# A change to a kernel

A Trainium2 kernel in raw Bass for eight cores. Each change is traced through the code before it is run; then its result is given, and at the end why.

## The inputs

From the reference program:

~~~python
D_MODEL = 1024
BATCH = 8
SEQ = 2048
DEPTH = 1
GRID_W = 64
CTX_LEN = 256
HEAD_DIM = 128
N_Q_HEADS = D_MODEL // HEAD_DIM
N_KV_HEADS = N_Q_HEADS // 4
GQA_GROUP = N_Q_HEADS // N_KV_HEADS
Q_WIDTH = N_Q_HEADS * HEAD_DIM
KV_WIDTH = N_KV_HEADS * HEAD_DIM
FOURIER_GROUP = 128
N_FOURIER_GROUPS = 4
FOURIER_WIDTH = N_FOURIER_GROUPS * FOURIER_GROUP
N_BRANCHES = 2
IN_WIDTH = Q_WIDTH + 2 * KV_WIDTH + FOURIER_WIDTH + N_BRANCHES * D_MODEL
D_FF = 2816
Q_BLOCK = 128
AXIS_ROPE_DIM = HEAD_DIM // 2
ROPE_THETA = 10000.0
EPS = 1e-6
N_MOD = 9
ATTN_SCALE = HEAD_DIM ** -0.5
kernel_name = 'hybrid_gqa_fourier_macaron_dit_layer'
def setup_inputs(seed: int = 0) -> dict:
    key = jax.random.key(seed)
    ks = jax.random.split(key, 20)
    L = DEPTH
    def w(k, shape, fan_in):
        return jax.random.normal(k, shape, jnp.float32) * fan_in ** -0.5
    def gain(k, shape):
        return 1.0 + 0.05 * jax.random.normal(k, shape, jnp.float32)
    return {
        'x': jax.random.normal(ks[0], (BATCH, SEQ, D_MODEL), jnp.float32),
        'c': jax.random.normal(ks[1], (BATCH, D_MODEL), jnp.float32),
        'ctx': jax.random.normal(ks[2], (BATCH, CTX_LEN, D_MODEL), jnp.float32),
        'c_ctx': jax.random.normal(ks[3], (D_MODEL,), jnp.float32),
        'w_ada': w(ks[4], (L, D_MODEL, N_MOD * D_MODEL), D_MODEL),
        'b_ada': 0.02 * jax.random.normal(ks[5], (L, N_MOD * D_MODEL), jnp.float32),
        'norm_ffn1': gain(ks[6], (L, D_MODEL)),
        'w_ffn1_in': w(ks[7], (L, D_MODEL, 2 * D_FF), D_MODEL),
        'w_ffn1_out': w(ks[8], (L, D_FF, D_MODEL), D_FF),
        'norm_mix': gain(ks[9], (L, D_MODEL)),
        'w_in': w(ks[10], (L, D_MODEL, IN_WIDTH), D_MODEL),
        'q_norm': gain(ks[11], (L, HEAD_DIM)),
        'k_norm': gain(ks[12], (L, HEAD_DIM)),
        'w_attn_branch': w(ks[13], (L, Q_WIDTH, D_MODEL), Q_WIDTH),
        'w_fourier_branch': w(ks[14], (L, FOURIER_WIDTH, D_MODEL), FOURIER_WIDTH),
        'w_out': w(ks[15], (L, D_MODEL, D_MODEL), D_MODEL),
        'norm_ffn2': gain(ks[16], (L, D_MODEL)),
        'w_ffn2_in': w(ks[17], (L, D_MODEL, 2 * D_FF), D_MODEL),
        'w_ffn2_out': w(ks[18], (L, D_FF, D_MODEL), D_FF),
    }
~~~

## The kernel

This version passes the check below. Parts that the changes do not touch are left out, as marked.

~~~python
import os
import numpy as np
import ml_dtypes
from contextlib import ExitStack
import concourse.bass as bass
import concourse.mybir as mybir
from concourse.bass_utils import run_bass_kernel_spmd
F32 = mybir.dt.float32
BF16 = mybir.dt.bfloat16
AF = mybir.ActivationFunctionType
ALU = mybir.AluOpType
D = 1024
SEQ = 2048
CTX = 256
# ... lines 15 to 22 left out
C_ONES, C_RPERM, C_CSC, C_COS, C_SIN, C_CS2, C_SGN, C_END = 0, 128, 256, 512, 2560, 4608, 4864, 5376
# ... lines 24 to 31 left out
def inherit(new, old):
    toks = []
    for b in old:
        if b.w is not None:
            toks.append(b.w)
# ... lines 37 to 43 left out
class Prog:
# ... lines 45 to 54 left out
    def _collect(self, eng, reads, writes, extra):
# ... lines 56 to 72 left out
        for k, v in need.items():
# ... lines 74 to 78 left out
            out.append((k, v))
        return out
    def _commit(self, tok, reads, writes):
# ... lines 82 to 84 left out
        for b in reads:
            b.r.append(tok)
    def op(self, eng, fn, reads=(), writes=(), extra=()):
        waits = self._collect(eng, reads, writes, extra)
        self.cnt[eng] += 1
        tok = (eng, self.cnt[eng])
        sems = self.sems
        def run(e, waits=waits, fn=fn, eng=eng):
            for k, v in waits:
                e.wait_ge(sems[k], v)
            ins = fn(e)
            ins.then_inc(sems[eng], 1)
        self.q[eng].append(run)
        self._commit(tok, reads, writes)
        return tok
    def dma(self, eng, fn, buf, reads=(), writes=None, n=1):
# ... lines 101 to 103 left out
        if buf.dsem is None:
            buf.dsem = ("d", self.n_dsem)
            self.n_dsem += 1
            self.semkeys.append(buf.dsem)
            self.dbufs.append(buf)
# ... lines 109 to 116 left out
        self.q[eng].append(run)
        self._commit(tok, reads, writes)
        return tok
    def wait(self, eng, toks):
# ... lines 121 to 127 left out
        self.q[eng].append(run)
# ... lines 129 to 133 left out
    def build(self, stack):
# ... lines 135 to 141 left out
        def _(e):
# ... lines 143 to 145 left out
        def _(e):
# ... lines 147 to 149 left out
        def _(e):
# ... lines 151 to 153 left out
        def _(e):
# ... lines 155 to 157 left out
        def _(e):
            for c in q["sp"]:
                c(e)
class WStream:
    def __init__(self, P, slots):
        self.P = P
# ... lines 164 to 166 left out
    def request(self, src, nel=2048):
        h = {"src": src, "nel": nel, "slot": None}
        self.pending.append(h)
        self._pump()
        return h
    def _pump(self):
        while self.pending and self.free:
# ... lines 174 to 179 left out
            src = h["src"]
            h["tok"] = self.P.dma("pool", lambda e, view=view, src=src: [e.dma_start(out=view, in_=src, max_dma_last_dim=8192)], buf)
# ... lines 182 to 184 left out
    def done(self, h):
        if not any(h["slot"] is s for s in self.retired):
            self.free.append(h["slot"])
        self._pump()
# ... lines 189 to 198 left out
class Spread:
    def __init__(self, thunks, points):
        self.th = list(thunks)
        self.n = len(self.th)
        self.points = points
        self.at = 0
        self.done = 0
    def pop(self):
        self.at += 1
        want = min(self.n, -(-self.n * self.at // self.points))
        while self.done < want:
            self.th[self.done]()
            self.done += 1
    def drain(self):
        while self.done < self.n:
            self.th[self.done]()
            self.done += 1
def kv(ap, c):
    return ap.rearrange("p (k c) -> p k c", c=c)
def build_program(stage=9):
# ... lines 219 to 223 left out
    cbf_d = dt("cbf", [128, C_END], BF16, kind="ExternalInput").ap()
# ... lines 225 to 235 left out
    hs_d = dt("hs", [4, 128, NCH * 512], BF16, kind="Internal").ap()
    qs_d = dt("qs", [3, 128, NCH * 512], BF16, kind="Internal").ap()
    with ExitStack() as st:
        P = Prog(nc)
        sb = lambda name, shape, dtype: st.enter_context(nc.sbuf_tensor(name, shape, dtype))
# ... lines 241 to 244 left out
        tmpf = sb("tmpf", [128, 8, 512], F32)
        tbf = sb("tbf", [128, 4, 512], BF16)
        cbf = sb("cbf_sb", [128, C_END], BF16)
# ... lines 248 to 256 left out
        ps = [st.enter_context(nc.psum_tensor("ps%d" % i, [128, 512], F32)) for i in range(8)]
        ps_b = [Buf("ps%d" % i) for i in range(8)]
        tmpf_b = [Buf("tmpf%d" % i) for i in range(8)]
# ... lines 260 to 263 left out
        cbf_b, trig_b, vecs_b, csb_b, eps_b = (Buf("cbf"), Buf("trig"), Buf("vecs"), Buf("csb"), Buf("eps"))
        mods_b = [Buf("mods%d" % i) for i in range(3)]
        cols_b = [Buf("cols%d" % i) for i in range(16)]
        ones_bf = cbf[:, C_ONES:C_ONES + 128]
        rperm_bf = cbf[:, C_RPERM:C_RPERM + 128]
        csc_bf = cbf[:, C_CSC:C_CSC + 256]
        cs2_bf = cbf[:, C_CS2:C_CS2 + 256]
        sgn_bf = cbf[0:1, C_SGN:C_SGN + 512]
        cos_bf = cbf[:, C_COS:C_COS + 2048]
        sin_bf = cbf[:, C_SIN:C_SIN + 2048]
        W = WStream(P, ring_slots)
        xring = [(arena[:, 22528 + i * 2048:22528 + (i + 1) * 2048], Buf("xring%d" % i)) for i in range(4)]
        if stage >= 2:
            W.free.extend(xring)
        P.dma("sp", lambda e: [e.dma_start(out=vecs[:], in_=vecs_d)], vecs_b)
        xld_b = [[Buf("xld%d_%d" % (t, i)) for i in range(2)] for t in range(5)]
        def load_x(t, eng="sp"):
            for i in range(2):
                if t < 4:
                    src = x_d[t].rearrange("p (k n) -> p k n", n=512)[:, 4 * i:4 * i + 4, :]
                    dst = xT[:, 4 * i:4 * i + 4, t * 512:(t + 1) * 512]
                    bufs = [xT_b[m][t] for m in range(4 * i, 4 * i + 4)]
                else:
                    src = ctx_d.rearrange("p (k n) -> p k n", n=CTX)[:, 4 * i:4 * i + 4, :]
                    dst = cxT[:, 4 * i:4 * i + 4, :]
                    bufs = cxT_b[4 * i:4 * i + 4]
                P.dma(eng, lambda e, src=src, dst=dst: [e.dma_start(out=dst, in_=src)], xld_b[t][i], writes=bufs)
        load_x(0)
        P.dma("sp", lambda e: [e.dma_start(out=cbf[:, 0:C_COS], in_=cbf_d[:, 0:C_COS])], cbf_b)
# ... lines 293 to 296 left out
        def ada_request(t):
            ada_req[t] = W.request(w_ada_d[t])
# ... lines 299 to 305 left out
        def derive(dst, r, isc, vnorm, mb):
            P.op("dve", lambda e: e.scalar_tensor_tensor(out=cols[:, dst, :], in0=mcol(r, isc), scalar=1.0,
                                                          in1=vecs[:, vnorm:vnorm + 8], op0=ALU.add, op1=ALU.mult),
                 reads=[mb, vecs_b], writes=[cols_b[dst]])
        def cpy(dst, r, i, mul, mb):
            P.op("dve", lambda e: e.tensor_scalar(out=cols[:, dst, :], in0=mcol(r, i), scalar1=float(mul), scalar2=None,
                                                   op0=ALU.mult), reads=[mb], writes=[cols_b[dst]])
        def ada_tile(t):
            wv, wb = W.use(ada_req[t])
            wv3 = kv(wv, 256)
            def mm(e, t=t, wv3=wv3):
                for j in range(2):
                    ch = t * 2 + j
                    for k in range(8):
                        ins = e.matmul(ps[7][:, 2 * ch:2 * ch + 2], wv3[:, k, j * 128:(j + 1) * 128], csb[:, k, :],
                                       start=(k == 0), stop=(k == 7))
                return ins
            P.op("pe", mm, reads=[wb, csb_b], writes=[ps_b[7]])
            W.done(ada_req[t])
        ADA_PARTS = {"0a": (0, 16), "0b": (16, 24), "1": (24, 48), "2": (48, 72)}
        mods_pb = {k: Buf("mods" + k) for k in ADA_PARTS}
        def ada_finish(part):
            c0, c1 = ADA_PARTS[part]
            mb = mods_pb[part]
            for r in range(2):
                P.op("dve", lambda e, r=r: e.tensor_tensor(out=mods[:, r, c0:c1],
                                                            in0=ps[7][:, 2 * c0:2 * c1].rearrange("p (c r) -> p c r", r=2)[:, :, r],
                                                            in1=vecs[:, V_BADA + c0:V_BADA + c1], op=ALU.add),
# ... lines 334 to 356 left out
        def mh_thunks(xsl, xbufs, ntok, ia, ish, hsl, hbufs, statbank, sqs=None, ts=(0, 1, 2, 3), sq_eng="act", affs=("pool",)):
# ... lines 358 to 360 left out
            t_ln, t_r = ts[0], ts[1]
            def A(m):
                sq, sq_b = sqs[m % ns]
                sq = sq[:, 0:ntok]
                if sq_eng == "act":
                    P.op("act", lambda e: e.activation(out=sq, in_=xsl(m), func=AF.Square), reads=[xbufs[m]], writes=[sq_b])
                else:
                    P.op(sq_eng, lambda e: e.tensor_tensor(out=sq, in0=xsl(m), in1=xsl(m), op=ALU.mult), reads=[xbufs[m]],
                         writes=[sq_b])
            def B(m):
                sq, sq_b = sqs[m % ns]
                sq = sq[:, 0:ntok]
                P.op("pe", lambda e: e.matmul(ps[statbank][:, 0:ntok], ones_bf, sq, start=(m == 0), stop=(m == 7)),
                     reads=[sq_b, cbf_b], writes=[ps_b[statbank]])
            def lnexp():
                P.op("act", lambda e: e.activation(out=tmpf[:, t_ln, 0:ntok], in_=ps[statbank][:, 0:ntok], func=AF.Ln,
                                                   bias=epsc[:, 0:1], scale=1.0 / D),
                     reads=[ps_b[statbank], eps_b], writes=[tmpf_b[t_ln]])
# ... lines 379 to 385 stand in the diff
                if aff == "act":
                    P.op("act", lambda e: e.activation(out=hsl(m), in_=tmpf[:, tt, 0:ntok], func=AF.Identity,
                                                       bias=cols[:, ish, m:m + 1], scale=cols[:, ia, m:m + 1]),
                         reads=[tmpf_b[tt], cols_b[ia], cols_b[ish]], writes=[hbufs[m]])
                else:
                    P.op(aff, lambda e: e.tensor_scalar(out=hsl(m), in0=tmpf[:, tt, 0:ntok], scalar1=cols[:, ia, m:m + 1],
                                                        scalar2=cols[:, ish, m:m + 1], op0=ALU.mult, op1=ALU.add),
                         reads=[tmpf_b[tt], cols_b[ia], cols_b[ish]], writes=[hbufs[m]])
            th = [lambda m=m: A(m) for m in range(ns)]
            for m in range(NCH):
                if m + ns < NCH:
                    th.append(lambda m=m: (B(m), A(m + ns)))
                else:
                    th.append(lambda m=m: B(m))
            th.append(lnexp)
            for m in range(NCH):
                th.append(lambda m=m: pair(m))
            return th
        def lat_block(t):
            return dict(xsl=lambda m, t=t: xT[:, m, t * 512:(t + 1) * 512], xb=[xT_b[m][t] for m in range(NCH)], ntok=512)
        ctx_block = dict(xsl=lambda m: cxT[:, m, :], xb=cxT_b, ntok=256)
        GROUPS = [(0, 2), (2, 2), (10, 1), (4, 2), (6, 2), (8, 2)]
        def ffn_requests(wi_d, wo_d, gi):
            t0, nt = GROUPS[gi]
            hg, hu = [], []
            for i in range(nt):
                hg.append(W.request(wi_d[t0 + i]))
                hu.append(W.request(wi_d[11 + t0 + i]))
            return hg, hu, [W.request(wo_d[t0 + i]) for i in range(nt)]
        def ffn_prepare(blocks, offs):
            for bi, b in enumerate(blocks):
                b["h"] = arena[:, offs[bi]:offs[bi] + NCH * b["ntok"]].rearrange("p (k n) -> p k n", n=b["ntok"])
                b["hb"] = [Buf("hT%d_%d" % (bi, m)) for m in range(NCH)]
# ... lines 419 to 425 stand in the diff
                last_side=None):
            tiles = {0: pre}
            def ada_req4():
                got = []
                if with_ada:
                    for _ in range(4):
                        if ada_pending:
                            t = ada_pending.pop(0)
                            ada_request(t)
                            got.append(t)
# ... lines 436 to 449 left out
            for gi, (t0, nt) in enumerate(GROUPS):
# ... lines 451 to 453 left out
                if gi == 0 and not blocks[0].get("built"):
                    if first_block is not None:
                        first_block()
                    else:
                        for th in ffn_mh_thunks(blocks, 0):
                            th()
                if last and last_start is not None:
                    last_start()
                wg = [W.use(h) for h in hg]
                wu = [W.use(h) for h in hu]
                wo = [W.use(h) for h in ho]
                def ffn_in_unit(b, pa, jj, between, wg=wg, wu=wu):
# ... lines 466 to 485 left out
                    P.op("act", lambda e: e.activation(out=tmpf[:, sg, 0:n], in_=ps[pg][:, 0:n], func=AF.Silu),
                         reads=[ps_b[pg]], writes=[tmpf_b[sg]])
                    P.op("dve", lambda e: e.tensor_tensor(out=act[pa][:, jj, 0:n], in0=ps[pu][:, 0:n], in1=tmpf[:, sg, 0:n],
                                                          op=ALU.mult),
                         reads=[ps_b[pu], tmpf_b[sg]], writes=[act_b[pa][jj]])
                    between()
                def ffn_out_thunks(b, pa, wo=wo, cg=cg, after_m=None):
                    n = b["ntok"]
                    def one(m):
# ... lines 495 to 502 left out
                        P.op("dve", lambda e: e.scalar_tensor_tensor(out=b["xsl"](m), in0=ps[po][:, 0:n],
                                                                     scalar=cols[:, b["ig"], m:m + 1], in1=b["xsl"](m),
                                                                     op0=ALU.mult, op1=ALU.add),
                             reads=[ps_b[po], cols_b[b["ig"]], b["xb"][m]], writes=[b["xb"][m]])
# ... lines 507 to 509 left out
                for bi, b in enumerate(blocks):
# ... lines 511 to 526 left out
                    for h in carry_w:
                        W.done(h)
# ... lines 529 to 537 left out
                for h in hg + hu:
                    W.done(h)
                carry_w = ho
                ada_now = ada_req4()
                if gi + 2 < len(GROUPS):
                    if gi + 3 == len(GROUPS) and not W.pending:
                        W.prefer(xring)
                    tiles[gi + 2] = ffn_requests(wi_d, wo_d, gi + 2)
            def finish():
                for h in carry_w:
                    W.done(h)
# ... lines 549 to 551 left out
        for t in ORDER1:
# ... lines 553 to 556 left out
            blocks.append(b)
        ffn_prepare(blocks, [0, 4096, 6144, 10240, 14336])
        pre = ffn_requests(w1i_d, w1o_d, 0)
        def first_block():
            b = blocks[0]
            xr = [arena[:, 18432 + i * 1024:18432 + (i + 1) * 1024].bitcast(F32) for i in range(4)]
            xr += [arena[:, 30720 + i * 1024:30720 + (i + 1) * 1024].bitcast(F32) for i in range(4)]
            xr_b = [Buf("xr%d" % i) for i in range(8)]
# ... lines 565 to 572 stand in the diff
                dst = b["h"][:, m, :]
                if m in (1, 5):
                    P.op("act", lambda e, m=m, dst=dst: e.activation(out=dst, in_=xr[m], func=AF.Identity,
                                                                      bias=cols[:, 1, m:m + 1], scale=cols[:, 0, m:m + 1]),
                         reads=[xr_b[m], cols_b[0], cols_b[1]], writes=[b["hb"][m]])
                else:
                    P.op("pool" if m == 3 else "dve",
                         lambda e, m=m, dst=dst: e.tensor_scalar(out=dst, in0=xr[m], scalar1=cols[:, 0, m:m + 1],
                                                                 scalar2=cols[:, 1, m:m + 1], op0=ALU.mult, op1=ALU.add),
                         reads=[xr_b[m], cols_b[0], cols_b[1]], writes=[b["hb"][m]])
        def load_next(bi):
            if bi < 5:
                P.wait("sp", [("pe", P.cnt["pe"])])
                load_x(ORDER1[bi])
                if bi == 4:
                    P.dma("sp", lambda e: [e.dma_start(out=cbf[:, C_COS:C_END], in_=cbf_d[:, C_COS:C_END])], trig_b)
# ... lines 589 to 599 left out
            b = lat_block(t) if t < 4 else dict(ctx_block)
            b.update(ia=3, ish=4) if t < 4 else b.update(ia=12, ish=13)
            return b
        def p1_mh(t, **kw):
# ... lines 604 to 610 stand in the diff
                p1w[nm] = W.request(win_d[i])
        def ffn1_last_side(bi):
            if bi == 2:
                inherit(hA_b, ffn1_blocks[0]["hb"])
# ... lines 615 to 628 left out
        fA = arena[:, 18432:26632].rearrange("p (g n) -> p g n", n=2050)
        UW = arena[:, 26632:34824].rearrange("p (g b n) -> p g b n", b=8, n=256)
        kT_b = [[Buf("kT%d_%d" % (h, t)) for t in range(5)] for h in range(2)]
        V_b = [Buf("V%d" % s) for s in range(18)]
        f_b = [[Buf("f%d_%d" % (g, t)) for t in range(5)] for g in range(4)]
        UW_b = [[Buf("UW%d_%d" % (g, i)) for i in range(4)] for g in range(4)]
        yf_b = [[Buf("yf%d_%d" % (g, t)) for t in range(4)] for g in range(4)]
        flat = lambda x: [z for y in x for z in (flat(y) if isinstance(y, list) else [y])]
        inherit(flat(kT_b), ffn1_blocks[2]["hb"] + ffn1_blocks[3]["hb"])
        inherit(V_b, ffn1_blocks[3]["hb"] + ffn1_blocks[4]["hb"])
# ... lines 639 to 644 stand in the diff
        qst_b = [Buf("qst%d" % i) for i in range(4)]
        pt_b = [Buf("pt2_%d" % i) for i in range(2)]
        sq_pt = [(pt2[:, i, :], pt_b[i]) for i in range(2)]
# ... lines 648 to 655 stand in the diff
            par, pb = hcnt[0] % 2, hcnt[0] % 3
            hcnt[0] += 1
            qn, qn_b = qns[pb][0][:, 0:n], qns[pb][1]
            sq, sq_b = tbf[:, 2 + par, 0:n], tbf_b[2 + par]
            rv, rv_b = tmpf[:, par, 0:n], tmpf_b[par]
            qc, qc_b = tmpf[:, 2 + par, 0:n], tmpf_b[2 + par]
            rs, rs_b = tmpf[:, 4, 0:n], tmpf_b[4]
            def mm(e):
                for k in range(8):
                    ins = e.matmul(ps[pb][:, 0:n], w3[:, k, co:co + 128], hh[:, k, :], start=(k == 0), stop=(k == 7))
                return ins
            P.op("pe", mm, reads=[w_b] + hh_b, writes=[ps_b[pb]])
            P.op("act", lambda e: e.activation(out=sq, in_=ps[pb][:, 0:n], func=AF.Square), reads=[ps_b[pb]], writes=[sq_b])
            def norm():
                P.op("pe", lambda e: e.matmul(ps[3][:, 0:n], ones_bf, sq, start=True, stop=True),
                     reads=[sq_b, cbf_b], writes=[ps_b[3]])
# ... lines 672 to 675 left out
                P.op("dve", lambda e: e.scalar_tensor_tensor(out=o, in0=ps[pb][:, 0:n], scalar=vecs[:, vgain:vgain + 1], in1=rv,
                                                             op0=ALU.mult, op1=ALU.mult),
                     reads=[ps_b[pb], vecs_b, rv_b], writes=[o_b])
            def cosm():
                if t < 4:
                    P.op("pool", lambda e: e.tensor_tensor(out=qc, in0=qn, in1=cos_bf[:, t * 512:t * 512 + n], op=ALU.mult),
                         reads=[qn_b, trig_b], writes=[qc_b])
            def rope():
                if t < 4:
                    P.op("pe", lambda e: e.matmul(ps[6][:, 0:n], rperm_bf, qn, start=True, stop=True),
                         reads=[qn_b, cbf_b], writes=[ps_b[6]])
                    P.op("dve", lambda e: e.tensor_tensor(out=rs, in0=ps[6][:, 0:n], in1=sin_bf[:, t * 512:t * 512 + n],
# ... lines 688 to 693 stand in the diff
            hh, hh_b = P1[t]
            key0 = 0 if t == 4 else 256 + t * 512
            kb = 0 if t == 4 else t + 1
            class _W3(dict):
                def __missing__(self, nm):
                    self[nm] = kv(W.use(p1w[nm])[0], 256)
                    return self[nm]
            class _Wb(dict):
                def __missing__(self, nm):
                    self[nm] = W.use(p1w[nm])[1]
                    return self[nm]
            w3, wb = _W3(), _Wb()
            def v_unit(i):
                s = key0 // 128 + i
                pv = light_bank()
                def mmv(e):
                    for k in range(8):
                        ins = e.matmul(ps[pv][:, 0:256], hh[:, k, i * 128:(i + 1) * 128], w3["v"][:, k, :],
                                       start=(k == 0), stop=(k == 7))
                    return ins
                P.op("pe", mmv, reads=[wb["v"]] + hh_b, writes=[ps_b[pv]])
                P.op("dve", lambda e: e.tensor_copy(out=Vt[:, s, :], in_=ps[pv][:, 0:256]), reads=[ps_b[pv]], writes=[V_b[s]])
            def f_unit(g):
                pf = light_bank()
                nm = "f%d" % (g // 2)
                co = (g % 2) * 128
                def mmf(e):
                    for k in range(8):
                        ins = e.matmul(ps[pf][:, 0:512], w3[nm][:, k, co:co + 128], hh[:, k, :], start=(k == 0), stop=(k == 7))
                    return ins
                P.op("pe", mmf, reads=[wb[nm]] + hh_b, writes=[ps_b[pf]])
                fo = (fA[:, g, 0:512], fA[:, g, 512:1024], fA[:, g, 2048:1536:-1], fA[:, g, 1536:1024:-1])[t]
                P.op("act", lambda e: e.copy(out=fo, in_=ps[pf][:, 0:512]), reads=[ps_b[pf]], writes=[f_b[g][t]])
            def rel(*names):
                if last:
                    for nm in names:
# ... lines 730 to 740 stand in the diff
                heads = 10
            sp = Spread(side, max(1, 2 * heads - 4))
            for u in range(heads):
                if u < 2:
                    post = p1_head(b, t, hh, hh_b, w3["k"], wb["k"], u * 128, V_KN, kT[:, u, key0:key0 + n], kT_b[u][kb])
                    fin = None
                else:
                    h = u - 2
                    nm = "q%d" % (h // 2)
                    post = p1_head(b, t, hh, hh_b, w3[nm], wb[nm], (h % 2) * 128, V_QN, qstage[:, h, :], cxT_b[h])
# ... lines 751 to 758 left out
                for f in sched[u]:
                    f()
                sp.pop()
                if u == 1:
                    rel("k")
                if u == 3:
                    rel("f0", "f1")
                if u == 7:
                    rel("v")
                if u >= 3 and u % 2 == 1:
                    rel("q%d" % ((u - 3) // 2))
# ... lines 770 to 788 left out
        def h_store(t):
            hh, hh_b = P1[t]
            P.dma("sp", lambda e: [e.dma_start(out=hs_d[t], in_=hh)], hs_b[t], reads=hh_b)
        h_store(0)
        def f1_end():
            f1_done()
# ... lines 795 to 800 stand in the diff
            b = p1_block(t)
            h, hb = P1[t]
            return mh_thunks(b["xsl"], b["xb"], b["ntok"], b["ia"], b["ish"], lambda m: h[:, m, :], hb, 7, sqs=sq_pt,
                             ts=(5, 5, 6, 7), sq_eng="pool")
        p1_run(1, p1_mh2(2), False)
        h_store(2)
        inherit(flat(UW_b), hC_b)
        p1_run(2, p1_mh2(3), False)
# ... lines 809 to 816 stand in the diff
        for i in range(4):
            for j in range(4):
                p2req[i]["mid"].append((W.request(win_d[8 + j]), W.request(win_d[12 + j]), W.request(wfb_d[j], 1024),
                                        W.request(wab_d[j])))
            p2req[i]["o"] = [W.request(wo_d[j]) for j in range(4)]
        inherit(flat(yf_b), hA_b + hB_b)
        sd = [arena[:, 18432 + i * 1026:18432 + (i + 1) * 1026].bitcast(F32) for i in range(4)]
        sd_b = [Buf("sd%d" % i) for i in range(4)]
        u1k = tmpf[0:1, 2, 0:256].bitcast(BF16)
        u1k_b = tmpf_b[2]
        alt_bf = cbf[:, C_CSC + 64:C_CSC + 65]
# ... lines 828 to 858 stand in the diff
                        ins = e.matmul(ps[6][0:1, g * 128:(g + 1) * 128], fA[:, g, 2048:2049], csc_bf[:, 0:128], start=True, stop=True)
# ... lines 860 to 868 stand in the diff
                for i in range(4):
                    c = 512 if i < 2 else 0
                    P.op("dve", lambda e, i=i, c=c: e.memset(sd[i][:, c:c + 1], 0.0), writes=[sd_b[i]])
            th.append(zero)
            def seq(g, bank, odd, sin):
                def part(c):
                    def f():
                        bufs, tl = [], []
                        for a in (2 * c, 2 * c + 1):
                            kt = 4 * odd + a
                            wv, wb_ = W.use(tab_req[kt // 2])
                            tl.append((a, wv[:, (kt % 2) * 1024 + sin * 512:(kt % 2) * 1024 + sin * 512 + 512], UW[:, g, kt, :]))
                            bufs += [wb_, UW_b[g][kt // 2]]
                        def mm(e):
                            for a, tap, uw in tl:
                                last = a == 3
                                extra = last and not odd
                                ins = e.matmul(ps[bank][:, 0:512], uw[:, sin * 128:sin * 128 + 128], tap, start=(a == 0),
                                               stop=last and not extra)
                                if sin and not odd:
                                    ins = e.matmul(ps[bank][:, 511:512], uw[:, 0:128], alt_bf, start=False, stop=False)
                                if extra:
                                    lhs = u1k[:, g * 128:(g + 1) * 128]
                                    if sin:
                                        ins = e.matmul(ps[bank][:, 511:512], lhs, sgn_bf[:, 0:1], start=False, stop=True)
                                    else:
                                        ins = e.matmul(ps[bank][:, 0:512], lhs, sgn_bf, start=False, stop=True)
                            return ins
                        P.op("pe", mm, reads=bufs + [u1k_b, cbf_b, trig_b], writes=[ps_b[bank]])
                    return f
                th.append(part(0))
                th.append(part(1))
            def comb(sin):
                tt, tt_b = tmpf[:, sin, :], tmpf_b[sin]
                off = 1 if sin else 0
                def evac():
                    P.op("act", lambda e: e.activation(out=tt, in_=ps[7][:, 0:512], func=AF.Copy, scale=1.0 / 512.0),
                         reads=[ps_b[7]], writes=[tt_b])
                    for j in range(2):
                        o = sd[2 * sin + j][:, off:off + 512]
                        P.op("dve", lambda e, o=o, j=j: e.scalar_tensor_tensor(out=o, in0=ps[6][:, 0:512], scalar=1.0 / 512.0, in1=tt,
                                                                               op0=ALU.mult,
                                                                               op1=ALU.add if j == 0 else ALU.subtract),
                             reads=[ps_b[6], tt_b], writes=[sd_b[2 * sin + j]])
                th.append(lambda: late.append(evac))
            def final(g, i):
                def f():
                    s1, d1, s2, d2 = sd
                    if i == 0:
                        o, a, b_, op, rb = yfour[:, g, 0:512], s1[:, 0:512], s2[:, 0:512], ALU.subtract, (0, 2)
                    elif i == 1:
                        o, a, b_, op, rb = yfour[:, g, 1023:511:-1], d1[:, 1:513], d2[:, 1:513], ALU.add, (1, 3)
                    elif i == 2:
                        o, a, b_, op, rb = yfour[:, g, 1024:1536], d1[:, 0:512], d2[:, 0:512], ALU.subtract, (1, 3)
                    else:
                        o, a, b_, op, rb = yfour[:, g, 2047:1535:-1], s1[:, 1:513], s2[:, 1:513], ALU.add, (0, 2)
                    P.op("pool", lambda e: e.tensor_tensor(out=o, in0=a, in1=b_, op=op), reads=[sd_b[j] for j in rb],
                         writes=[yf_b[g][i]])
                return f
            for g in range(4):
                seq(g, 6, 0, 0)
                seq(g, 7, 1, 0)
                comb(0)
                gap(3)
# ... lines 933 to 941 stand in the diff
                inherit(hq_b[0] + hq_b[1] + qt_b[1], flat(f_b) + sd_b)
                inherit(qt_b[1] + mg_b, flat(UW_b))
                q_load(1)
                h_load(0)
                h_load(1)
            th.append(end)
            return th
# ... lines 949 to 951 left out
        hq_b = [[Buf("hq%d_%d" % (i, m)) for m in range(NCH)] for i in range(2)]
        qt_b = [cxT_b, [Buf("qt1_%d" % m) for m in range(NCH)]]
        mg_b = [Buf("mg%d" % m) for m in range(NCH)]
        PTs = [(arena[:, 17408 + i * 512:17408 + (i + 1) * 512], Buf("PT%d" % i)) for i in range(2)]
# ... lines 956 to 961 stand in the diff
        def h_load(i):
            t = ORDER2[i]
            for j in range(2):
# ... lines 965 to 973 left out
        def merge_thunks(i):
            t = ORDER2[i]
            Y, Y_b = qt[i % 2], qt_b[i % 2]
            hh, hh_b = hq[i % 2], hq_b[i % 2]
            r = p2req[i]
            th = []
            def chunks(bank, getw, c0, rhs, rhs_b, nk, fin):
                for c in range(nk // 2):
                    def f(c=c):
                        w3, w_b = getw()
                        def mm(e):
                            for k in (2 * c, 2 * c + 1):
                                ins = e.matmul(ps[bank][:, 0:512], w3[:, k, c0:c0 + 128], rhs(k), start=(k == 0),
                                               stop=(k == nk - 1))
                            return ins
                        P.op("pe", mm, reads=[w_b] + rhs_b[2 * c:2 * c + 2], writes=[ps_b[bank]])
                        if c == nk // 2 - 1:
                            fin()
                    th.append(f)
            def wget(h):
                def g():
                    v, b = W.use(h)
                    return kv(v, 256), b
                return g
            for m in range(NCH):
# ... lines 999 to 1004 stand in the diff
                def gate(bank, slot):
# ... lines 1006 to 1022 stand in the diff
                    q_load(i + 2)
                    h_load(i + 2)
                if i == 3:
                    inherit([s[1] for s in xring[0:2]], hq_b[1])
                    inherit([s[1] for s in xring[2:4]], qt_b[1])
                    W.restore(xring)
            last_ab = th[-1]
            th[-1] = lambda: (last_ab(), reload())
            b = lat_block(t)
            for m in range(NCH):
                bank = 6 + m % 2
                def fin_o(m=m, bank=bank):
                    P.op("dve", lambda e: e.scalar_tensor_tensor(out=b["xsl"](m), in0=ps[bank][:, 0:512],
                                                                 scalar=cols[:, 5, m:m + 1], in1=b["xsl"](m),
                                                                 op0=ALU.mult, op1=ALU.add),
                         reads=[ps_b[bank], cols_b[5], b["xb"][m]], writes=[b["xb"][m]])
                    if m % 2 == 1:
                        W.done(r["o"][m // 2])
                chunks(bank, wget(r["o"][m // 2]), (m % 2) * 128, lambda k: mg[:, k, :], mg_b, 8, fin_o)
            n0 = len(th) - 32
            th[n0:n0 + 8] = [th[n0 + j] for j in (0, 1, 2, 4, 5, 3, 6, 7)]
            return th
# ... lines 1045 to 1051 stand in the diff
        defer = {}
        steps = [(i, h, s) for i in range(4) for h in range(8) for s in range(18)]
        def s_op(g):
            i, h, s = steps[g]
# ... lines 1056 to 1061 left out
        def pv_op(g):
# ... lines 1063 to 1065 left out
            role = ROLE[s]
            PT, PT_b = PTs[g % NPT]
            acc, acc_b = accs[h % 2]
            if role == "P":
                def f(e):
                    e.matmul(ps[po][:, 0:512], Vt[:, s, kvh * 128:(kvh + 1) * 128], PT, start=False, stop=(s == 17))
                    return e.matmul(ps[5][:, 0:512], ones_bf, PT, start=(s == P0), stop=False)
                P.op("pe", f, reads=[V_b[s], PT_b, cbf_b], writes=[ps_b[po], ps_b[5]])
# ... lines 1074 to 1076 left out
            if role == "D" and s == 1:
                PA, PA_b = PTs[(g - 1) % NPT]
# ... lines 1079 to 1081 left out
            elif role == "G" and s == G[1]:
                PA, PA_b = PTs[(g - G[1] + G[0]) % NPT]
# ... lines 1084 to 1086 left out
            if s == 17:
                Q, Q_b = qt[i % 2], qt_b[i % 2]
                def join():
                    P.op("dve", lambda e: e.tensor_tensor(out=acc, in0=acc, in1=accg, op=ALU.add), reads=[acc_b, accg_b],
                         writes=[acc_b])
                def den():
                    P.op("pe", lambda e: e.matmul(ps[5][:, 0:512], ones_f[:], acc, start=False, stop=True),
                         reads=[acc_b, onesf_b], writes=[ps_b[5]])
# ... lines 1095 to 1102 stand in the diff
        for g in range(len(steps)):
            i, h, s = steps[g]
            if h == 0 and s == 0 and i == 0:
                fill = fourier_thunks()
                assert len(fill) <= 140, len(fill)
            if h == 0 and s == 0 and i > 0:
# ... lines 1109 to 1112 left out
                for f in late:
                    f()
                del late[:]
                fill = merge_thunks(i - 1)
            PT, PT_b = PTs[g % NPT]
            P.op("act", lambda e, g=g, PT=PT: e.activation(out=PT, in_=ps[g % 3][:, 0:512], func=AF.Exp, scale=ATTN_SCALE),
                 reads=[ps_b[g % 3]], writes=[PT_b])
            for f in late:
                f()
            del late[:]
# ... lines 1123 to 1129 left out
            if g in defer:
                defer.pop(g)()
        while fill:
            fill.pop(0)()
        for k in sorted(defer):
            defer[k]()
        ffn2_blocks = []
        for t in ORDER2:
            b = lat_block(t); b.update(ia=6, ish=7, ig=8); ffn2_blocks.append(b)
# ... lines 1139 to 1142 left out
        for bi in (0, 1):
            early += ffn_mh_thunks(ffn2_blocks, bi, statbank=5, ts=(4, 4, 5, 6))
            ffn2_blocks[bi]["built"] = True
        fill = merge_thunks(3)
        for k, th in enumerate(fill):
            for f in late:
                f()
            del late[:]
            th()
# ... lines 1152 to 1164 left out
        for th in f2_out:
            th()
# ... lines 1167 to 1171 left out
def _consts():
# ... lines 1173 to 1184 left out
    cb[:, C_CSC:C_CSC + 128] = np.cos(ang)
    cb[:, C_CSC + 128:C_CSC + 256] = np.sin(ang)
# ... lines 1187 to 1197 left out
    cbf = cb.astype(bf)
# ... lines 1199 to 1201 left out
    cbf = cb.astype(bf)
# ... lines 1203 to 1210 left out
    _CACHE["c"] = (cbf, tabs.astype(bf))
# ... lines 1212 to 1223 left out
def kernel(x, c, ctx, c_ctx, w_ada, b_ada, norm_ffn1, w_ffn1_in, w_ffn1_out, norm_mix, w_in, q_norm, k_norm,
           w_attn_branch, w_fourier_branch, w_out, norm_ffn2, w_ffn2_in, w_ffn2_out, _stage=9, _ncores=8):
    f = lambda a: np.ascontiguousarray(np.asarray(a, dtype=np.float32))
    cbf, tabs = _consts()
# ... lines 1228 to 1232 left out
    shared = dict(cbf=cbf, tabs=tabs, w_ada=_pack_k(f(w_ada)[0]), w_ffn1_in=_pack_k(f(w_ffn1_in)[0]),
# ... lines 1234 to 1237 left out
    for b in range(_ncores):
# ... lines 1239 to 1251 left out
        in_maps.append(m)
# ... lines 1253 to 1255 left out
~~~

## The check

Each version is built for the chip and then run in the instruction-level simulator with its race detector on. The run must end, and the outputs must be finite and agree with the reference within bounds. A version can fail by a data race, a semaphore race, a deadlock, NaN or inf, wrong values, a read of memory that it has not written, or a refusal by the build. The simulator fills memory that was never written with NaN and refuses most reads of bytes that still belong to an earlier tile. The race detector takes semaphore waits and drains, with what follows from them, as order. Queue order serves between TensorE's matmuls and transposes, except in the row-tile case below; on another engine it does not order a compute instruction's write after an earlier compute instruction's read, whatever the distance. It also counts as data races, when nothing orders them, two engines on one PSUM bank and 32-partition quadrant, reads included; two matmuls from different row tiles of one tiling mode into one bank and quadrant; and two Pool instructions in which different Q7 cores both read or both write the same 16 partitions, the cores being counted from each operand's start partition. A wait on an engine's compute instruction covers its earlier compute instructions. Most reads of SBUF or PSUM bytes last written under another tensor's name are refused, padding included.

## Change 1, to the kernel above

~~~diff
--- before.py
+++ after.py
@@ -379,7 +379,7 @@
                 P.op("act", lambda e: e.activation(out=tmpf[:, t_r, 0:ntok], in_=tmpf[:, t_ln, 0:ntok], func=AF.Exp, scale=-0.5),
                      reads=[tmpf_b[t_ln]], writes=[tmpf_b[t_r]])
             def pair(m):
-                tt = ts[2 + m % 2]
+                tt = ts[2 + m % (len(ts) - 2)]
                 P.op("dve", lambda e: e.tensor_tensor(out=tmpf[:, tt, 0:ntok], in0=xsl(m), in1=tmpf[:, t_r, 0:ntok], op=ALU.mult),
                      reads=[xbufs[m], tmpf_b[t_r]], writes=[tmpf_b[tt]])
                 aff = affs[m % len(affs)]
@@ -419,7 +419,7 @@
         def ffn_mh_thunks(blocks, bi, statbank=6, **kw):
             b = blocks[bi]
             return mh_thunks(b["xsl"], b["xb"], b["ntok"], b["ia"], b["ish"], lambda m: b["h"][:, m, :], b["hb"], statbank,
-                             **{"affs": ("act", "pool"), **kw})
+                             **{"affs": ("act", "pool"), "ts": (0, 0, 1, 2, 3, 6, 7), **kw})
         act = [arena[:, 18432 + i * 2048:18432 + (i + 1) * 2048].rearrange("p (k n) -> p k n", n=512) for i in range(2)]
         act_b = [[Buf("act%d_%d" % (i, j)) for j in range(4)] for i in range(2)]
         def ffn(wi_d, wo_d, blocks, pre, with_ada=False, after_out=None, pre_block=None, first_block=None, last_start=None,
@@ -565,8 +565,8 @@
             for th in ffn_mh_thunks(blocks, 0)[:12]:
                 th()
             for m in range(NCH):
-                P.op("dve", lambda e, m=m: e.tensor_tensor(out=xr[m], in0=b["xsl"](m), in1=tmpf[:, 1, :], op=ALU.mult),
-                     reads=[b["xb"][m], tmpf_b[1]], writes=[xr_b[m]])
+                P.op("dve", lambda e, m=m: e.tensor_tensor(out=xr[m], in0=b["xsl"](m), in1=tmpf[:, 0, :], op=ALU.mult),
+                     reads=[b["xb"][m], tmpf_b[0]], writes=[xr_b[m]])
             for t in range(8):
                 ada_consume(t)
             for m in range(NCH):
@@ -604,7 +604,7 @@
             b = p1_block(t)
             h, hb = P1[t]
             return mh_thunks(b["xsl"], b["xb"], b["ntok"], b["ia"], b["ish"], lambda m: h[:, m, :], hb, 6,
-                             affs=("act", "pool"), **kw)
+                             affs=("act", "pool"), ts=(0, 0, 1, 2, 3, 6, 7), **kw)
         def ffn1_last_start():
             W.retire(xring)
             for nm, i in (("k", 4), ("v", 5), ("f0", 6), ("f1", 7), ("q0", 0), ("q1", 1), ("q2", 2), ("q3", 3)):
@@ -639,6 +639,7 @@
         inherit(hB_b, ffn1_blocks[2]["hb"])
         inherit(flat(f_b), [s[1] for s in xring[0:3]])
         inherit(flat(UW_b), [s[1] for s in xring[2:4]])
+        alt_bf = cbf[:, C_CSC + 64:C_CSC + 65]
         qstage = cxT[:].rearrange("p k n -> p (k n)").bitcast(BF16).rearrange("p (k n) -> p k n", n=512)
         hs_b = [Buf("hs%d" % t) for t in range(4)]
         qs_b = [[Buf("qs%d_%d" % (t, i)) for i in range(4)] for t in range(3)]
@@ -648,8 +649,11 @@
         lcnt = [0]
         hcnt = [0]
         qns = [(tbf[:, 0, :], tbf_b[0]), (tbf[:, 1, :], tbf_b[1]), (pt3[:], Buf("pt3"))]
+        light1 = [True]
         def light_bank():
             lcnt[0] += 1
+            if light1[0]:
+                return 7
             return 4 + lcnt[0] % 2
         def p1_head(b, t, hh, hh_b, w3, w_b, co, vgain, dst, dst_b):
             n = b["ntok"]
@@ -688,6 +692,31 @@
                                                           op=ALU.mult), reads=[ps_b[6], trig_b], writes=[rs_b])
                     P.op("dve", lambda e: e.tensor_tensor(out=dst, in0=qc, in1=rs, op=ALU.add), reads=[qc_b, rs_b], writes=[dst_b])
             return norm, cosm, rope
+        def chan(g, pr):
+            bank = light_bank()
+            def half(a):
+                def f():
+                    blk = 2 * pr + a
+                    c0 = 256 * (blk % 4)
+                    if blk < 4:
+                        l1, l2 = fA[:, g, c0:c0 + 256:2], fA[:, g, 1024 + c0:1024 + c0 + 256:2]
+                    else:
+                        l1, l2 = fA[:, g, c0 + 1:c0 + 257:2], fA[:, g, 1025 + c0:1025 + c0 + 256:2]
+                    def mm(e):
+                        e.matmul(ps[bank][:, a * 256:(a + 1) * 256], l1, csc_bf, start=True, stop=False)
+                        return e.matmul(ps[bank][:, a * 256:(a + 1) * 256], l2, cs2_bf, start=False, stop=True)
+                    P.op("pe", mm, reads=f_b[g] + [cbf_b, trig_b], writes=[ps_b[bank]])
+                    if a == 1:
+                        out = UW[:, g, 2 * pr:2 * pr + 2, :]
+                        src = ps[bank][:].rearrange("p (b n) -> p b n", n=256)
+                        if pr % 2 == 0:
+                            P.op("dve", lambda e: e.tensor_copy(out=out, in_=src), reads=[ps_b[bank]], writes=[UW_b[g][pr]])
+                        else:
+                            P.op("act", lambda e: e.copy(out=out, in_=src), reads=[ps_b[bank]],
+                                                     writes=[UW_b[g][pr]])
+                return f
+            half(0)()
+            half(1)()
         def p1_run(t, side, last, outs=None, outs_done=None):
             b = p1_block(t)
             n = b["ntok"]
@@ -730,11 +759,13 @@
                         W.done(p1w[nm])
             V = lambda i: (lambda: v_unit(i))
             F = lambda i: (lambda: f_unit(i))
+            C = lambda i: (lambda: chan(i // 4, i % 4))
             if t == 4:
                 sched = [[V(0)], [V(1)]]
                 heads = 2
             elif last:
-                sched = [[F(0)], [F(1)], [F(2)], [F(3)], [V(0)], [V(1)], [V(2)], [V(3)], [], []]
+                sched = [[F(0)], [F(1)], [F(2)], [F(3)], [V(0), C(0), C(1)], [V(1), C(2), C(3)], [V(2), C(4), C(5)],
+                         [V(3), C(6), C(7)], [C(8), C(9)], [C(10), C(11)]]
                 heads = 10
             else:
                 sched = [[V(0)], [V(1)], [V(2)], [V(3)], [F(0)], [F(1)], [F(2)], [F(3)], [], []]
@@ -795,6 +826,7 @@
             inherit(flat(f_b), flat(act_b))
             P.op("dve", lambda e: e.memset(fA[:, :, 1024:1025], 0.0), writes=[f_b[g][4] for g in range(4)])
         p1_run(0, [], False, outs=f1_out, outs_done=f1_end)
+        light1[0] = False
         p1_run(4, [], False)
         h_store(1)
         def p1_mh2(t):
@@ -809,8 +841,11 @@
         h_store(3)
         tab_req = []
         p1_run(3, [], True)
-        for _ in range(3):
+        for j in range(3):
             pipe_step(None)
+            chan(3, j)
+            if j == 2:
+                chan(3, 3)
         for j in range(4):
             tab_req.append(W.request(tabs_d[j]))
         p2req = [dict(mid=[], o=[]) for _ in range(4)]
@@ -828,31 +863,6 @@
         def fourier_thunks():
             th = []
             gap = lambda n: th.extend([None] * n)
-            def chan(g, pr):
-                bank = 6 + (g * 4 + pr) % 2
-                def half(a):
-                    def f():
-                        blk = 2 * pr + a
-                        c0 = 256 * (blk % 4)
-                        if blk < 4:
-                            l1, l2 = fA[:, g, c0:c0 + 256:2], fA[:, g, 1024 + c0:1024 + c0 + 256:2]
-                        else:
-                            l1, l2 = fA[:, g, c0 + 1:c0 + 257:2], fA[:, g, 1025 + c0:1025 + c0 + 256:2]
-                        def mm(e):
-                            e.matmul(ps[bank][:, a * 256:(a + 1) * 256], l1, csc_bf, start=True, stop=False)
-                            return e.matmul(ps[bank][:, a * 256:(a + 1) * 256], l2, cs2_bf, start=False, stop=True)
-                        P.op("pe", mm, reads=f_b[g] + [cbf_b, trig_b], writes=[ps_b[bank]])
-                        if a == 1:
-                            out = UW[:, g, 2 * pr:2 * pr + 2, :]
-                            src = ps[bank][:].rearrange("p (b n) -> p b n", n=256)
-                            if pr % 2 == 0:
-                                P.op("dve", lambda e: e.tensor_copy(out=out, in_=src), reads=[ps_b[bank]], writes=[UW_b[g][pr]])
-                            else:
-                                late.append(lambda: P.op("act", lambda e: e.copy(out=out, in_=src), reads=[ps_b[bank]],
-                                                         writes=[UW_b[g][pr]]))
-                    return f
-                th.append(half(0))
-                th.append(half(1))
             def u1024():
                 def mm(e):
                     for g in range(4):
@@ -860,9 +870,6 @@
                     return ins
                 P.op("pe", mm, reads=[f_b[g][2] for g in range(4)] + [cbf_b], writes=[ps_b[6]])
                 P.op("dve", lambda e: e.tensor_copy(out=u1k, in_=ps[6][0:1, 0:512]), reads=[ps_b[6]], writes=[u1k_b])
-            for g in range(4):
-                for pr in range(4):
-                    chan(g, pr)
             th.append(u1024)
             def zero():
                 inherit(sd_b, flat(f_b))
@@ -933,9 +940,10 @@
                 seq(g, 6, 0, 1)
                 seq(g, 7, 1, 1)
                 comb(1)
-                gap(2)
+                gap(3)
                 for i in range(4):
                     th.append(final(g, i))
+                gap(10)
             def end():
                 for h in tab_req:
                     W.done(h)
@@ -956,6 +964,7 @@
         inherit([p[1] for p in PTs], ffn1_blocks[4]["hb"])
         PTs += [(pt2[:, i, :], pt_b[i]) for i in range(2)]
         PTs += [(tbf[:, i, :], tbf_b[i]) for i in range(4)]
+        PTs.append(qns[2])
         NPT = len(PTs)
         hld_b = [[Buf("hld%d_%d" % (i, j)) for j in range(2)] for i in range(2)]
         qld_b = [[Buf("qld%d_%d" % (i, j)) for j in range(2)] for i in range(2)]
@@ -999,6 +1008,9 @@
                 hga, hgf, hfb, hab = r["mid"][m // 2]
                 c0 = (m % 2) * 128
                 sa, sf = 2 * (m % 2), 2 * (m % 2) + 1
+                def rel(h, m=m):
+                    if m % 2 == 1:
+                        W.done(h)
                 def tanh(bank, slot):
                     P.op("act", lambda e: e.activation(out=tmpf[:, slot, :], in_=ps[bank][:, 0:512], func=AF.Tanh, scale=0.5),
                          reads=[ps_b[bank]], writes=[tmpf_b[slot]])
@@ -1006,17 +1018,17 @@
                     P.op("dve", lambda e: e.scalar_tensor_tensor(out=tmpf[:, slot, :], in0=tmpf[:, slot, :], scalar=1.0,
                                                                  in1=ps[bank][:, 0:512], op0=ALU.add, op1=ALU.mult),
                          reads=[tmpf_b[slot], ps_b[bank]], writes=[tmpf_b[slot]])
-                def fin_ab(m=m, sa=sa, sf=sf, hs=r["mid"][m // 2]):
+                def fin_ab(m=m, sa=sa, sf=sf, hs=(hab,)):
                     gate(7, sa)
                     P.op("pool", lambda e: e.tensor_tensor(out=mg[:, m, :], in0=tmpf[:, sa, :], in1=tmpf[:, sf, :], op=ALU.add),
                          reads=[tmpf_b[sa], tmpf_b[sf]], writes=[mg_b[m]])
                     if m % 2 == 1:
                         for hnd in hs:
                             W.done(hnd)
-                chunks(6, wget(hga), c0, lambda k: hh[:, k, :], hh_b, 8, lambda sa=sa: late.append(lambda: tanh(6, sa)))
-                chunks(7, wget(hgf), c0, lambda k: hh[:, k, :], hh_b, 8, lambda sf=sf: late.append(lambda: tanh(7, sf)))
+                chunks(6, wget(hga), c0, lambda k: hh[:, k, :], hh_b, 8, lambda sa=sa, rel=rel, hga=hga: (late.append(lambda: tanh(6, sa)), rel(hga)))
+                chunks(7, wget(hgf), c0, lambda k: hh[:, k, :], hh_b, 8, lambda sf=sf, rel=rel, hgf=hgf: (late.append(lambda: tanh(7, sf)), rel(hgf)))
                 chunks(6, wget(hfb), c0, lambda k: yfour[:, k, t * 512:(t + 1) * 512], [yf_b[g][t] for g in range(4)], 4,
-                       lambda sf=sf: gate(6, sf))
+                       lambda sf=sf, rel=rel, hfb=hfb: (gate(6, sf), rel(hfb)))
                 chunks(7, wget(hab), c0, lambda k: Y[:, k, :], Y_b, 8, fin_ab)
             def reload():
                 if i + 2 < 4:
@@ -1045,7 +1057,7 @@
         accs = [(tmpf[:, 7, :], tmpf_b[7]), (tmpf[:, 5, :], tmpf_b[5])]
         accg, accg_b = tmpf[:, 4, :], tmpf_b[4]
         rec, rec_b = tmpf[:, 6, :], tmpf_b[6]
-        ROLE = "DDGDDGDDGDGDGDGPPP"
+        ROLE = "DDGGDGDGDGDGDDDPPP"
         P0 = ROLE.index("P")
         G = [k for k in range(18) if ROLE[k] == "G"]
         late = []
@@ -1095,8 +1107,8 @@
                     P.op("dve", lambda e: e.reciprocal(out=rec, in_=ps[5][:, 0:512]), reads=[ps_b[5]], writes=[rec_b])
                     P.op("dve", lambda e: e.tensor_tensor(out=Q[:, h, :], in0=ps[po][:, 0:512], in1=rec, op=ALU.mult),
                          reads=[ps_b[po], rec_b], writes=[Q_b[h]])
-                defer[g + 2] = join
-                defer[g + 4] = den
+                defer[g + 3] = join
+                defer[g + 7] = den
         s_op(0)
         s_op(1)
         fill = []
~~~

### Trace

1. The hunks in order:
 - `pair`: the temp slot becomes `ts[2 + m % (len(ts) - 2)]`.
 - `ffn_mh_thunks`, `p1_mh`: `ts=(0, 0, 1, 2, 3, 6, 7)` on `tmpf`.
 - `first_block`: reads `tmpf[:, 0, :]` with `tmpf_b[0]`.
 - `alt_bf` gets an earlier definition.
 - `light_bank`: returns 7 while `light1[0]`; cleared after `p1_run(0)`.
 - `chan`: moved out of `fourier_thunks`, on `light_bank`, evacuated at once to `UW`.
 - `p1_run` last: `C(0)`..`C(11)`; four `chan(3, .)` follow it.
 - Fourier: chan thunks removed, gaps lengthened.
 - `PTs.append(qns[2])`.
 - `merge_thunks`: weights are released one by one.
 - `ROLE` and the `defer` offsets change.

2. Norm temps. With seven entries, m = 0..7 gives `ts[2 + m % 5]`: slots 1,2,3,6,7,1,2,3. The four-entry callers, `ts=(5, 5, 6, 7)` and `ts=(4, 4, 5, 6)`, keep m % 2. Slot 0 now holds both Ln and its Exp. The Exp is elementwise, in place, on one address pattern, and the Ln's token in `tmpf_b[0]` orders it. Does slot 0 survive until pair 7? In the printed code `p1_head` writes slots 0 and 1 as `rv`, so the old slot 1 was exposed to the same writer. `p1_run(0)` and `p1_run(4)` carry no side thunks, and `p1_mh2` uses 5,5,6,7. The slot `sg` of the FFN is set in left-out lines. Each pair writes and reads its temp inside one thunk, so slots 6 and 7 need no life across thunks. `ffn_mh_thunks` merges `**kw` last, so the ffn2 caller's `ts` overrides without a duplicate. For `p1_mh` the callers are left out, so whether one passes `ts` is not shown.

3. `first_block` takes twelve thunks, which end with `lnexp`: the root now lands in slot 0, and the multiply reads slot 0 under `tmpf_b[0]`. Consistent.

4. Bank 7 in `p1_run(0)`. `v_unit` and `f_unit` write `ps[7]` with `start=True` and declare `ps_b[7]`, so evacuation is ordered. Could modulation sums still be in bank 7? `ada_tile` accumulates there, and `ada_finish` reads it. Part "1" must be finished for `ia=3`, `ish=4`; the emission place of part "2" is in left-out lines. A late one would give wrong values; nothing printed puts one there. `p1_run(1)` already uses statbank 7 for `p1_mh2(2)`, so the sums must be out soon after. This remains the least visible place.

5. `chan` operands. Block 0 reads columns 0:256:2 and 1024:1280:2; block 3 has c0 = 768 and reads 1792:2048:2; block 7 reads 769:1025:2 and 1793:2049:2. Column 1024 comes from the memset `fA[:, :, 1024:1025]` in `f1_end`; t = 2 writes 2048 down to 1537 and t = 3 writes 1536 down to 1025. All columns are written once `F(0)`..`F(3)` of t = 3 are emitted at u = 0..3, and `C(0)` comes at u = 4. `reads=f_b[g]` covers all five buffers. In the last run C(0)..C(11) cover g = 0..2; the tail loop gives chan(3,0), (3,1), (3,2), (3,3). All sixteen pairs occur.

6. `chan` banks: `light1[0]` is False, so 4 or 5, alternating; the heads use 0..2, 3 and 6. Half 1's `start=True` clears the written bits of the whole bank, as the Trainium skill's PSUM page states, but not data, and half 0's group is complete by then. Reads and writes carry `ps_b[bank]`, so PE against DVE or ACT is ordered by semaphore. Both copies go PSUM to SBUF bf16, legal on both engines.

7. Does writing `UW` during `p1_run(3)` hit a live h tile? `inherit(flat(UW_b), hC_b)` stands before `p1_run(2)`, so `UW` takes over hC's tokens at that point. The map of `P1` is left out. `yf_b` inherits `hA_b + hB_b` later, after `p1_run(3)`, which fits hA and hB as the last live tiles and hC as finished. The inherited xring tokens are older. Nothing printed contradicts the takeover.

8. Weight releases in the last run: `rel("f0", "f1")` at u = 3 follows F(3); `rel("v")` at u = 7 follows V(3). `chan` uses only constants, so it holds no ring slot.

9. Fourier thunks: `u1024` 1, `zero` 1, per group 8 seq + 2 comb + 6 gap + 4 final + 10 gap = 30, times 4 = 120, `end` 1: 123, under 140. `zero` inherits `sd_b` from `f_b`, which now holds the chan reads emitted earlier, so the fA-overlapping memset waits for them. `seq` reads `UW_b[g][kt // 2]`, each written by its chan. `evac` goes out through `late`, before `gap(3)` is exhausted, ahead of `final` and of the next use of banks 6 and 7.

10. PT ring: NPT becomes 9. `pt3` was used as qn, width 512, by matmul with a bf16 matrix; its Buf travels in the tuple, so the last heads' readers are waited for. The new ROLE has 18 letters, G = 2,3,5,7,9,11, nine D, P0 = 15. The first Pool pair looks back one step, g − 1, well inside nine slots.

11. `accg` is single. Join is emitted at g0 + 3; the next head's first G pair is pv step g0 + 4, emitted no sooner than iteration g0 + 4, so join comes first and `accg_b` orders the rest. Den at g0 + 7 precedes the next `start=(s == P0)` on bank 5, pv step g0 + 16. The accs alternate by head. Does merge read Q of head 7 too early? Den lands at step 6 of the next i. Merge has 8·14 + 32 = 144 thunks for 144 steps, and the hab chunk for k = 6,7 is thunk 13. Popping is left out; at one per step it comes after step 6. For i = 3, the sorted defers run before `merge_thunks(3)`.

12. Merge releases: `hga` serves m even and odd, and `rel` acts only at odd m after the last chunk's matmul is emitted, so the refill DMA sees that read in the slot's Buf. `fin_ab` now releases only `hab`; each handle is released once. `rel`, `hga`, `hgf` and `hfb` are bound as defaults.

13. Weighing: no certain fault. The riskiest new access is `UW` written while t = 3 still runs; `inherit(flat(UW_b), hC_b)` ahead of `p1_run(2)` closes it. What remains is the unseen end of the modulation sums in bank 7. The forecast is a pass.

Verdict before the run: it passes the check (chance of passing: 77 in 100).

### Result

The version passed the check. It also gave the right result on a Trainium2 chip.

## Why change 1 passed

A near version read memory that it had not written, or went out of bounds:

~~~text
RuntimeError: Attempt to read data for sbuf tensor tmpf (id: 10) accessed memory that's uninitialized
~~~

From that version to this one:

~~~diff
--- before.py
+++ after.py
@@ -566,6 +566,6 @@
                 th()
             for m in range(NCH):
-                P.op("dve", lambda e, m=m: e.tensor_tensor(out=xr[m], in0=b["xsl"](m), in1=tmpf[:, 1, :], op=ALU.mult),
-                     reads=[b["xb"][m], tmpf_b[1]], writes=[xr_b[m]])
+                P.op("dve", lambda e, m=m: e.tensor_tensor(out=xr[m], in0=b["xsl"](m), in1=tmpf[:, 0, :], op=ALU.mult),
+                     reads=[b["xb"][m], tmpf_b[0]], writes=[xr_b[m]])
             for t in range(8):
                 ada_consume(t)
~~~

The easiest place to break was the root's slot. The diff gives `ffn_mh_thunks` the default `"ts": (0, 0, 1, 2, 3, 6, 7)`, and `t_ln, t_r = ts[0], ts[1]`, so Ln and its in-place Exp both end in slot 0. Slot 1 becomes the first temp of `pair`. `first_block` runs only `ffn_mh_thunks(blocks, 0)[:12]`, which must stop after `lnexp` and before any `pair`; its own multiply writes `xr`. It therefore has to name the root slot itself, and the version that passed does: `in1=tmpf[:, 0, :]` with `reads=[b["xb"][m], tmpf_b[0]]`.

The near version kept `tmpf[:, 1, :]` and `tmpf_b[1]`. Nothing printed has written slot 1 by then, so the buffer had no write token to wait for and the bytes were never written. The message says just that: a read of `tmpf` that is "uninitialized". It names the tensor, not the slot, but those two lines are the whole difference, and the multiply's read of slot 1 is the only access they change.

The rule, that memory must be written before it is read, comes from the check's text and the message. In the kernel before the change, the same slot-1 read passed; the four-entry default `ts=(0, 1, 2, 3)` made slot 1 the root, so `lnexp` had written it.

The trace in hindsight. The forecast was right. Step 3 decided it: the root moves to slot 0 and the reader in `first_block` follows under `tmpf_b[0]`. Step 13 ranked the `UW` writes as riskiest instead, and the near run shows the slot index was a real break. Recounted: 123 Fourier thunks, nine PT slots, six G and nine D roles, 144 merge thunks.

Step 3's twelve thunks rest on the left-out `ns`; 12 fits ns = 3 (3 + 8 + 1). Steps 2, 4, 7 and 11 leaned on left-out `p1_mh` callers, the end of the bank 7 sums, the map of `P1` and the popping of `fill`. The pass settles that none of these fails the check, and the separate chip run gave the right result.

To carry over. When a change renumbers scratch slots through a shared tuple such as `ts`, check every reader outside the helper that names a slot by a literal index, above all one that runs only part of the helper's steps.
